# A change to a kernel

A Trainium2 kernel in raw Bass. Each change is traced through the code before it is run; then its result is given, and at the end why.

## The inputs

From the reference program:

~~~python
D_MODEL = 1024
BATCH = 1
SEQ = 512
DEPTH = 2
N_EVEN = (DEPTH + 1) // 2
N_ODD = DEPTH // 2
M_WIDTH = D_MODEL // 2
M_HEADS = 4
M_HEAD_DIM = M_WIDTH // M_HEADS
M_CONV = 4
QKV_BLOCK = 4
M_CHUNK = 64
S_WIDTH = D_MODEL // 2
S_GROUP = 16
S_GROUPS = S_WIDTH // S_GROUP
S_STATE = 64
DT_MIN = 1e-3
DT_MAX = 1e-1
IN_EVEN = 2 * M_WIDTH + S_WIDTH
MIX_EVEN = M_WIDTH + S_WIDTH
H_EXPAND = 128
H_HEADS = D_MODEL // H_EXPAND
H_WIDTH = H_HEADS * H_EXPAND
H_CHUNK = 64
IN_ODD = 4 * H_WIDTH
D_FF = -(-8 * D_MODEL // (3 * 256)) * 256
EPS = 1e-6
GRID_W = 64
CHUNK = 128
Q_BLOCK = 128
N_HEADS = 8
N_KV_HEADS = 2
HEAD_DIM = 64
GQA_GROUP = N_HEADS // N_KV_HEADS
ATTN_WIDTH = N_HEADS * HEAD_DIM
KV_WIDTH = N_KV_HEADS * HEAD_DIM
SG_HEADS = 8
SG_HEAD_DIM = 64
SG_WIDTH = SG_HEADS * SG_HEAD_DIM
MIX_WIDTH = ATTN_WIDTH + SG_WIDTH
IN_WIDTH = ATTN_WIDTH + 2 * KV_WIDTH + 2 * SG_WIDTH
D_FF_2 = 2816
CONV_W = 3
ROPE_THETA = 10000.0
_drawn_inputs = setup_inputs
def setup_inputs(seed=0):
    out = dict(first_inputs(seed))
    for name, value in second_inputs(seed + 1).items():
        if name != "x":
            out[name + "_2"] = value
    return out
def setup_inputs(seed=0):
    import zlib
    import numpy as np
    out = dict(_drawn_inputs(seed))
    spreads = {}
    factors = {'ab_conv_b': 3.871,
     'ab_a_re': 8.0,
     'ab_b_glu': 8.0,
     'c_lb_raw': 7.497,
     'q_norm_g_2': 7.096,
     'k_norm_g_2': 7.112,
     'sg_norm_g_2': 6.507,
     'sg_b_2': 3.343,
     'conv_b_2': 5.971}
    for name, (base, spread) in spreads.items():
        noise = np.random.default_rng([zlib.crc32(name.encode()), seed]).standard_normal(out[name].shape)
        drawn = base * np.exp(spread * noise) if base else spread * noise
        out[name] = __import__('jax').numpy.asarray(drawn.astype(out[name].dtype))
    for name, factor in factors.items():
        out[name] = (out[name] * factor).astype(out[name].dtype)
    return out
~~~

## The kernel

This version passes the check below. Parts that the changes do not touch are left out, as marked.

~~~python
from contextlib import ExitStack, contextmanager
import numpy as np
import concourse.bass as bass
from concourse import mybir
F32 = mybir.dt.float32
F32R = mybir.dt.float32r
ALU = mybir.AluOpType
ACT = mybir.ActivationFunctionType
AX = mybir.AxisListType
P = 128
SEQ = 512
D = 1024
KD = D // P
TT = SEQ // P
D_FF = 2816
KF = D_FF // P
# ... lines 17 to 23 stand in the diff
BY_VECTOR = tuple(u for u in range(UNITS) if u % 5 in (1, 3))
AB_ORDER = (0, 1, 2, 3, 8, 9, 10, 11, 4, 5, 6, 7)
PARTNERS = (4, 0, 1, 2, 3)
# ... lines 27 to 43 left out
GROUPS, GW, STATE = 32, 16, 64
# ... lines 45 to 48 left out
HEAD = 64
# ... lines 50 to 57 left out
def plan_rows():
    at = 0
    for name, count in (("norm", 64), ("attn_norm", 16), ("ffn_norm", 16), ("conv_w", 16), ("conv_b", 4),
                        ("mh_gain", 4), ("skip", 4), ("s5_d", 4),
                        ("b_glu", 4), ("lb_raw", 16), ("c_gain", 8), ("attn_gain", 8), ("sg_gain", 8),
# ... lines 63 to 97 left out
class Count:
    def __init__(self):
        self.seen, self.shift = {}, {}
    def __call__(self, sem, by=1):
        self.seen[sem.name] = self.seen.get(sem.name, 0) + by
        return self.now(sem)
    def now(self, sem):
        value = self.seen.get(sem.name, 0)
        return value if sem.name not in self.shift else self.shift[sem.name] + value
    @contextmanager
    def loop(self, eng, times, per):
        before = dict(self.seen)
# ... lines 110 to 118 left out
def program(nc, a):
    ctx = ExitStack()
    with ctx:
# ... lines 122 to 129 left out
        def sem(name):
            return ctx.enter_context(nc.semaphore(name))
# ... lines 132 to 144 left out
        shifted, ident, ones = lead[:, 0:2 * P], lead[:, P:2 * P], lead[:, 2 * P:3 * P]
# ... lines 146 to 164 left out
        def m(name, shape, kb, dt=F32):
            assert M0 + 1024 * kb + 4 * int(np.prod(shape[1:])) <= M1, name
            return place(name, shape, dt, at=M0 + int(1024 * kb))
# ... lines 168 to 201 left out
        s5_v = place("s5_v", [P, 16, GROUPS])
# ... lines 203 to 257 left out
        mixed = m("mixed", [P, SEQ], 44)
# ... lines 259 to 263 left out
        prob = tmp
        prob_t = [m("prob_t0", [P, TT, SEQ], 64), m("prob_t1", [P, TT, SEQ], 26),
                  hm("prob_t2", [P, TT, SEQ], 0), hm("prob_t3", [P, TT, SEQ], 16)]
        qk_sq = m("qk_sq", [P, 5, SEQ], 72)
        oa_parts = m("oa_parts", [P, 4, 2, SEQ], 72, F32R)
# ... lines 269 to 279 stand in the diff
        head_dev = small[:, 64:64 + 40]
        head_scale = small[:, 152:152 + 40]
        gate_dev = small[:, 104:104 + 32]
        top_score = small[:, 136:140]
        shift = small[:, 140:144]
        total = small[:, 192:208]
        share = small[:, 208:224]
        part_dev = small[:, 224:232]
        part_inv = small[:, 232:240]
        bank = [ctx.enter_context(nc.psum_tensor(f"bank{b}", [P, 512], F32)) for b in range(8)]
        us_dram = nc.dram_tensor("us_dram", [4 * P, STEP, CH], F32, kind="Internal").ap()
        ys_dram = nc.dram_tensor("ys_dram", [4 * P, STEP, CH], F32, kind="Internal").ap()
        bank_free = [sem(f"bank{b}_free") for b in range(8)]
# ... lines 293 to 306 left out
        inv_ready, scale_ready, pool_step, pool_part = (sem(k) for k in ("inv_ready", "scale_ready", "pool_step", "pool_part"))
# ... lines 308 to 319 left out
        qk_squared, qk_in, qk_summed, qk_rooted, qk_inverted, qk_spread, k_turned, q_turned = (
            sem(f"qk_{k}") for k in ("squared", "in", "summed", "rooted", "inverted", "spread", "k", "q"))
        qk_moved = [sem(f"qk_moved{v}") for v in range(2)]
        k_swapped, v_in, v_turned, v_copied = (sem(k) for k in ("k_swapped", "v_in", "v_turned", "v_copied"))
        vv_in, sgw_turned, sgw_copied, vv_turned, vv_copied, vv_summed, vv_rooted, vv_normal, gate_mixed, gated_ready = (
            sem(k) for k in ("vv_in", "sgw_turned", "sgw_copied", "vv_turned", "vv_copied", "vv_summed", "vv_rooted",
                             "vv_normal", "gate_mixed", "gated_ready"))
# ... lines 327 to 335 stand in the diff
            sem(f"lstm_{k}") for k in ("soft_ready", "tops_ready", "stab_ready", "low_row", "column_out", "top_out",
                                       "diag_ready", "weight_ready", "scored", "weighed"))
        num_out, num_in, var_ready, dev_ready, head_scaled, head_turned, skip_ready = (
# ... lines 339 to 342 left out
        out_turned, out_ready, out_copied, out_stored = (sem(f"out_{k}") for k in ("turned", "ready", "copied", "stored"))
# ... lines 344 to 347 left out
        parts = [["ab_in", "ab_glu", "ab_out"], ["ffn1", "ffn2"], ["c_in", "c_out"], ["ffn1", "ffn2"],
# ... lines 349 to 352 left out
        N_SLABS = sum(SIZE[s] for part in parts for s in part)
        def col(name, i=0):
            c = ROWS[name] + i
            return par[:, c:c + 1]
# ... lines 357 to 366 left out
        def load_twice(queue, landed, src, first):
            r, b = first % P, first // P
            for h in range(2):
                queue.dma_start(rows[r:r + src.shape[0], b, HEAD * h:HEAD * h + HEAD], src).then_inc(landed, 16)
# ... lines 371 to 373 left out
        def _(sp):
# ... lines 375 to 399 left out
            def pairs(w, v, at):
# ... lines 401 to 455 left out
            def ffn(i):
                pairs(a["ffn_w1"][i], a["ffn_w3"][i], 0)
# ... lines 458 to 463 left out
            def conv_ffn(i):
                pairs(a["w_up_2"][i], a["w_up_2"][i], D_FF)
# ... lines 466 to 476 left out
        def _(pool):
            n = Count()
            load_rows(pool, gains_in, a["norm_g"].rearrange("l j (k p) -> (l j k) p", p=P), ROWS["norm"])
            def add_squares(sq, ring=KD):
                n(sq_ready, 1)
                for k in range(1, KD - 1):
                    pool.wait_ge(sq_ready, n(sq_ready))
                    if k > 1:
                        pool.wait_ge(pool_step, n(pool_step))
# ... lines 486 to 507 stand in the diff
                pool.wait_ge(top_ready, n(top_ready))
                nc.gpsimd.tensor_scalar(shift[:, c:c + 1], top_score[:, c:c + 1], -1.0, head_scale[:, k:k + 1],
                                        ALU.mult, ALU.mult).then_inc(max_ready, 1)
            pool.wait_ge(raw_full[RING - 1], 16)
            for key, name in (("attn_norm_g_2", "attn_norm"), ("ffn_norm_g_2", "ffn_norm"), ("ab_conv_b", "conv_b"),
                              ("ab_mh_gain", "mh_gain"), ("ab_skip", "skip"), ("ab_d", "s5_d"), ("ab_b_glu", "b_glu"),
                              ("c_lb_raw", "lb_raw"), ("c_g_gain", "c_gain"), ("attn_out_g_2", "attn_gain"),
# ... lines 515 to 544 left out
            for i in range(2):
# ... lines 546 to 550 left out
                for h in range(8):
                    pool.dma_start(sgb[HEAD * (h % 2):HEAD * (h % 2) + HEAD, h // 2],
                                   a["sg_b_2"][i, h].partition_broadcast(HEAD)).then_inc(late_in, 16)
                pool.wait_ge(qk_in, i + 1)
                for place_, j in enumerate(PARTNERS):
                    moved = qk_moved[place_ % 2]
                    if place_ >= 2:
                        pool.wait_ge(moved, n.now(moved))
                    if place_ == 4:
                        pool.wait_ge(q_roped, 4 * i + 1)
                    for r in range(8):
                        to, at_ = (P // 8) * r, (P // 8) * (r ^ 1)
# ... lines 563 to 579 stand in the diff
            n = Count()
            at = {"slab": 0, "bank": 0}
            def take(b):
                pe.wait_ge(bank_free[b], n(bank_free[b]))
                return bank[b]
            def product(hi, lo, slabs, tiles, last=None, halfway=None, turn_at=KD // 2, each=None):
                for _ in range(tiles):
                    out = take(at["bank"] % RING)
                    kt = 0
                    for many in slabs:
                        s = at["slab"] % RING
                        pe.wait_ge(lo_done, n(lo_done))
                        for k in range(many):
                            if last and kt == sum(slabs) - 1:
                                pe.wait_ge(*last)
# ... lines 595 to 608 left out
            def products(hi, lo, slabs, tiles, last=None):
                times = tiles // RING
                per = [(lo_done, RING * len(slabs))] + [(bank_free[b], 1) for b in range(RING)]
                if times == 1:
                    product(hi, lo, slabs, RING, last)
                    return
                with n.loop(pe, times, per):
                    product(hi, lo, slabs, RING, last)
                at["slab"] += (times - 1) * RING * len(slabs)
                at["bank"] += (times - 1) * RING
            def spin(out, times):
                for _ in range(times):
                    nc.tensor.matmul(out[:, 0:P], ident, ident, start=True, stop=True)
            def open_group(hi, lo, highs=None, spins=0):
# ... lines 623 to 627 left out
                def part(k, first, last):
# ... lines 629 to 684 left out
            for t in range(TT + 1):
# ... lines 686 to 691 left out
                if t == 1:
                    pe.wait_ge(gains_in, 16 * row_dmas[gains_in])
                    nc.tensor.transpose(take(7)[:, 0:GAINS], rows[0:GAINS, 0], ident[0:GAINS, 0:GAINS]).then_inc(gains_turned, 1)
# ... lines 695 to 717 left out
            def turn_rows():
# ... lines 719 to 721 left out
                for b in range(ROW_BLOCKS):
                    r, c = block_rows(b), P * (b % 4)
                    nc.tensor.transpose(outs[b // 4][:, c:c + r], rows[0:r, b], ident[0:r, 0:r]).then_inc(par_turned, 1)
            def project():
# ... lines 726 to 729 left out
                nc.tensor.transpose(take(3)[:, 0:2 * GROUPS], s5_rows[:], ident[0:2 * GROUPS, 0:2 * GROUPS]).then_inc(s5_rows_turned, 1)
# ... lines 731 to 852 left out
            def tops(h):
                out = take(TOP_BANKS[h])
                nc.tensor.matmul(out[:], ident[0:M_HEADS, h:h + 1].to_broadcast([M_HEADS, P]), rowv[:, 3], start=True, stop=True).then_inc(top_out, 1)
# ... lines 856 to 1011 left out
            def gated(i):
# ... lines 1013 to 1044 left out
                for t in range(TT):
                    out = take(4 + t)
                    for f in range(4):
                        mm = nc.tensor.transpose(out[:, f * P:(f + 1) * P], vva[:, f, t * P:(t + 1) * P], ident)
# ... lines 1049 to 1058 left out
                def mix(j):
# ... lines 1060 to 1063 left out
                    for t in range(TT):
                        for hh in range(2):
                            mm = nc.tensor.matmul(out[HEAD * hh:HEAD * hh + HEAD, t * P:(t + 1) * P],
                                                  vv_tok[:, t, (2 * j + hh) * HEAD:(2 * j + hh + 1) * HEAD],
                                                  sgw_t[:, 2 * j + hh], start=True, stop=True)
# ... lines 1069 to 1076 left out
                def values(j, t):
                    b = VALUE_BANKS[i][j % 2]
# ... lines 1079 to 1082 left out
                    q = slice(t * P, (t + 1) * P)
                    for s in range(TT):
                        for h in (2 * j, 2 * j + 1):
                            r = HEAD * (h % 2)
                            mm = nc.tensor.matmul(out[r:r + HEAD, q], v_tok[:, s, HEAD * (h // 4):HEAD * (h // 4) + HEAD],
                                                  prob_t[h % 4][:, s, q], start=(s == 0), stop=(s == TT - 1))
                    if t == TT - 1:
                        mm.then_inc(head_done, 1)
                def turn_values():
                    out = take(5)
                    pe.wait_ge(v_in, n(v_in))
# ... lines 1094 to 1117 stand in the diff
                    if u == 1:
                        turn_values()
                    j, piece = (u - TT - 1) // (2 * TT), (u - TT - 1) % (2 * TT)
                    if j == 3:
                        values(3, piece)
                    elif j >= 0 and piece % 2:
# ... lines 1124 to 1132 stand in the diff
                first = at["bank"]
                def half(out, s, k0, k, hi, lo):
                    for w, v in ((w_hi, hi), (w_lo, hi), (w_hi, lo)):
# ... lines 1136 to 1141 left out
                for k in range(4):
                    pe.wait_ge(ua_split, n(ua_split))
# ... lines 1144 to 1148 left out
                pe.wait_ge(ua_summed, n(ua_summed))
                pe.wait_ge(oa_summed, n(oa_summed))
                for v, term in enumerate((ua_sum, oa_sum)):
# ... lines 1152 to 1155 left out
                for k in range(4):
                    pe.wait_ge(oa_split, n(oa_split))
                    for out, s in zip(outs, slots):
                        mm = half(out, s, 0, k, oa_hi, oa_lo)
                        if k == 3:
                            mm.then_inc(slab_done, 1)
                    if k == 1:
                        spreads = take(7), take((first + GROUP) % RING)
                        pe.wait_ge(inv_ready, n(inv_ready))
                        for v, out in enumerate(spreads):
                            for t in range(TT):
                                mm = nc.tensor.transpose(out[:, t * P:(t + 1) * P],
                                                         part_inv[:, TT * v + t:TT * v + t + 1].to_broadcast([P, P]), ident)
                        mm.then_inc(scale_ready, 1)
                for m_ in range(GROUP, KD):
# ... lines 1171 to 1173 left out
                    for k in range(4):
                        half(out, s, 0, k, oa_hi, oa_lo)
# ... lines 1176 to 1188 left out
            pe.wait_ge(x_ready, KD * (1 + len(parts)))
# ... lines 1190 to 1196 left out
        def _(act):
            n = Count()
            at = {"split": 0, "bank": 0}
            def split():
                if at["split"] < N_SLABS:
                    s = at["split"] % RING
                    act.wait_ge(raw_full[s], n(raw_full[s], 16))
                    nc.scalar.activation(w_hi[:, s], w_raw[:, s], ACT.Copy).then_inc(hi_done, 1)
# ... lines 1205 to 1223 left out
            def keep(k):
                act.wait_ge(x_raw_turned, k + 1)
                nc.scalar.activation(x[:, k], bank[k][:], ACT.Copy).then_inc(x_ready, 1)
                act.drain().then_inc(bank_free[k], 1)
            def high_of_normal(k):
                act.wait_ge(x_hat_turned, k + 1)
                nc.scalar.activation(h_hi[:, k], bank[4 + k % 4][:], ACT.Copy, scale=col("norm", k)).then_inc(h_high, 1)
# ... lines 1231 to 1237 left out
            def leave(y, sq, slabs, gain):
                first = at["bank"]
                load_root()
                for k in range(KD):
# ... lines 1242 to 1245 left out
                    nc.scalar.activation(sq[:, k], bank[b][:], ACT.Square).then_inc(sq_ready, 1)
                    if k < KD - 1:
                        split()
                    nc.scalar.activation(y[:, k], bank[b][:], ACT.Copy, scale=col("norm", gain + k)).then_inc(bank_free[b], 1)
# ... lines 1250 to 1256 left out
            def project():
                v = [s5_v[:, i] for i in range(16)]
                def main_in(t):
                    slab()
                    b = turned_bank()
                    nc.scalar.activation(xm[:, t], bank[b][:], ACT.Copy).then_inc(bank_free[b], 1)
# ... lines 1263 to 1302 left out
                for i in range(GROUPS // 4):
                    act.wait_ge(prep["pe_to_scalar"], n(prep["pe_to_scalar"]))
                    nc.scalar.activation(s5_in[:, 4 * i:4 * i + 4], bank[4 + i % 4][:].rearrange("p (g w) -> p g w", g=4),
                                         ACT.Copy).then_inc(bank_free[4 + i % 4], 1)
# ... lines 1307 to 1313 left out
                for j in range(STEP):
                    act.wait_ge(prep["pe_to_scalar"], n(prep["pe_to_scalar"]))
                    nc.scalar.activation(s5_conv[:, :, j], bank[5 + j % 3][:].rearrange("p (g w) -> p g w", g=GROUPS),
                                         ACT.Copy).then_inc(bank_free[5 + j % 3], 1)
# ... lines 1318 to 1327 left out
            def s5_core():
                for i in range(4):
                    act.wait_ge(s5["pe_to_scalar"], n(s5["pe_to_scalar"]))
                    nc.scalar.activation(s5_state[:, i], bank[4 + i][:].rearrange("p (g c) -> p g c", g=8),
                                         ACT.Copy).then_inc(s5["scalar_to_pe"], 1)
                for t in (2, 3):
                    gate_in(t)
                for i in range(4):
                    act.wait_ge(s5["pe_to_scalar"], n(s5["pe_to_scalar"]))
                    nc.scalar.activation(ys_step[:, 8 * i:8 * i + 8], bank[i][:].rearrange("p (g c) -> p g c", g=8),
                                         ACT.Copy).then_inc(bank_free[i], 1)
                act.drain().then_inc(ys_ready, 1)
            def lstm_gates():
# ... lines 1341 to 1347 left out
                nc.scalar.activation(r[3], r[2], ACT.Exp, scale=-1.0).then_inc(scalar_step, 1)
# ... lines 1349 to 1352 left out
            def s5_gelu():
# ... lines 1354 to 1360 left out
                for k in range(4):
# ... lines 1362 to 1364 left out
                    nc.scalar.activation(h_hi[:, k], ys[:, k], ACT.Copy).then_inc(mix_high, 1)
            def s5_glu():
                def gated_high(t):
                    act.wait_ge(mix_in, n(mix_in))
                    nc.scalar.activation(h_hi[:, 4 + t], gated_ys[:, t], ACT.Copy).then_inc(mix_high, 1)
                nc.scalar.activation(warm[:], eps[:], ACT.Sigmoid)
                for t in range(4):
                    b = GLU_BANKS[t]
                    act.wait_ge(slab_done, n(slab_done))
                    nc.scalar.activation(gate[:, t], bank[b][:], ACT.Sigmoid, bias=col("b_glu", t)).then_inc(bank_free[b], 1)
# ... lines 1375 to 1379 left out
            def lstm_heads():
# ... lines 1381 to 1406 left out
                def high(h):
                    act.wait_ge(mix_in, n(mix_in))
                    nc.scalar.activation(h_hi[:, h], lstm_v[:, h % 2], ACT.Copy).then_inc(mix_high, 1)
# ... lines 1410 to 1412 left out
                nc.scalar.activation(rowv[:, 5], rowv[:, 4], ACT.Exp, scale=-1.0).then_inc(low_row, 1)
# ... lines 1414 to 1418 left out
                for k in range(2):
                    nc.scalar.activation(xc[:, k], xc[:, k], ACT.Copy, scale=col("skip", k)).then_inc(skip_ready, 1)
                root(0)
                for k in range(2, 4):
                    nc.scalar.activation(xc[:, k], xc[:, k], ACT.Copy, scale=col("skip", k)).then_inc(skip_ready, 1)
# ... lines 1424 to 1447 left out
            def enter(gain):
                for k in range(KD):
                    act.wait_ge(x_ready, n(x_ready))
                    nc.scalar.activation(h_hi[:, k], x[:, k], ACT.Copy, scale=col(gain[0], gain[1] + k)).then_inc(h_high, 1)
                    nc.scalar.activation(sq_in[:, k], x[:, k], ACT.Square).then_inc(sq_ready, 1)
# ... lines 1453 to 1464 left out
            def c():
# ... lines 1466 to 1473 left out
                def turn(gemm, mixer):
                    if gemm:
                        sigmoid(0)
                    if mixer:
                        act.wait_ge(hgrn["pe_to_scalar"], n(hgrn["pe_to_scalar"]))
                        nc.scalar.activation(c_it[:].rearrange("p t w -> p (t w)"), bank[4][:], ACT.Copy).then_inc(bank_free[4], 1)
                        act.wait_ge(hgrn["pe_to_scalar"], n(hgrn["pe_to_scalar"]))
                        nc.scalar.activation(c_kt[:].rearrange("p t w -> p (t w)"), bank[7][:], ACT.Copy).then_inc(bank_free[7], 1)
# ... lines 1482 to 1485 left out
                    if mixer:
                        act.wait_ge(hgrn["pe_to_scalar"], n(hgrn["pe_to_scalar"]))
                        nc.scalar.activation(c_o[:], bank[5][:], ACT.Square).then_inc(hgrn["scalar_to_pe"], 1)
                    if gemm:
# ... lines 1490 to 1494 left out
                        nc.scalar.activation(tmp[:, 1], c_d[:], ACT.Exp, scale=-1.0).then_inc(hgrn["scalar_to_vector"], 1)
                        slab()
                    if mixer:
                        act.wait_ge(hgrn["pe_to_scalar"], n(hgrn["pe_to_scalar"]))
                        nc.scalar.activation(tmp[:, 2], bank[6][:], ACT.Ln, bias=eps[:, 0:1], scale=1.0 / P).then_inc(scalar_step, 1)
                        act.wait_ge(scalar_step, n(scalar_step))
                        nc.scalar.activation(tmp[:, 2], tmp[:, 2], ACT.Exp, scale=-0.5).then_inc(hgrn["scalar_to_vector"], 1)
# ... lines 1502 to 1510 left out
            def gated(i):
                if i == 0:
                    enter(("attn_norm", 0))
                for t in IN_ORDER:
# ... lines 1515 to 1524 left out
                    if t < 5:
                        nc.scalar.activation(qk_sq[:, t], bank[b][:], ACT.Square).then_inc(qk_squared, 1)
                        nc.scalar.activation(qa[:, t], bank[b][:], ACT.Copy, scale=col("q_norm" if t < 4 else "k_norm", i))\
# ... lines 1528 to 1533 left out
                    for j in {12: (0, 1), 13: (2,), 6: (3,)}.get(t, ()):
                        act.wait_ge(q_roped, n(q_roped))
                        for hh in range(2):
                            r = slice(HEAD * hh, HEAD * hh + HEAD)
                            nc.scalar.activation(q_parts[r, 2 * j + hh], qa[r, j], ACT.Copy).then_inc(q_high, 1)
                    if t == 13:
                        act.drain().then_inc(vv_in, 1)
                    if t == 6:
                        for v in range(2):
                            act.wait_ge(sgw_turned, n(sgw_turned))
                            nc.scalar.activation(sgw_t[:, 4 * v:4 * v + 4].rearrange("p h w -> p (h w)"), bank[6 + v][:],
                                                 ACT.Copy).then_inc(bank_free[6 + v], 1)
                        act.drain().then_inc(sgw_copied, 1)
                    if t == 7:
                        for v in range(TT):
                            act.wait_ge(vv_turned, n(vv_turned))
                            nc.scalar.activation(prob_t[0][:, v], bank[4 + v][:], ACT.Square)
                            nc.scalar.activation(vv_tok[:, v], bank[4 + v][:], ACT.Copy).then_inc(bank_free[4 + v], 1)
                        act.drain().then_inc(vv_copied, 1)
                    if t == 9:
                        act.wait_ge(vv_summed, n(vv_summed))
                        nc.scalar.activation(gate_dev, gate_dev, ACT.Sqrt, bias=eps[:, 0:1], scale=1.0 / HEAD).then_inc(vv_rooted, 1)
                def exps(u):
                    c = 2 * (5 * (u % TT) + u // TT // 2) + u // TT % 2
                    if u >= 4:
                        act.wait_ge(prob_turned, UNITS * i + u - 3)
                    act.wait_ge(max_ready, n(max_ready))
                    at_ = u % (4 * TT)
                    b = SCORE_BANKS[i][u % 3]
                    nc.scalar.activation(prob[:, u % 4], bank[b][:], ACT.Exp, bias=shift[:, u % 4:u % 4 + 1],
                                         scale=head_scale[:, c:c + 1], accum_out=total[:, at_:at_ + 1]).then_inc(exp_ready, 1)
                    if u >= UNITS - LOOK:
                        act.drain().then_inc(bank_free[b], 1)
                def gated_high(j):
# ... lines 1568 to 1575 stand in the diff
                for u in range(UNITS):
                    if u + 2 < UNITS:
                        exps(u + 2)
                    h, t = u // TT, u % TT
                    if u not in BY_VECTOR:
                        act.wait_ge(prob_turned, UNITS * i + u + 1)
                        nc.scalar.activation(prob_t[h % 4][:, :, t * P:(t + 1) * P],
                                             bank[6 + u % 2][:].rearrange("p (s w) -> p s w", s=TT),
                                             ACT.Copy).then_inc(bank_free[6 + u % 2], 1)
                        act.drain().then_inc(copied_by_scalar, 1)
                    if u == 1:
                        act.wait_ge(v_turned, n(v_turned))
                        nc.scalar.activation(v_tok[:].rearrange("p t w -> p (t w)"), bank[5][:], ACT.Copy).then_inc(bank_free[5], 1)
# ... lines 1589 to 1596 stand in the diff
                nc.scalar.activation(part_dev, bank[7][:, 0:2 * TT], ACT.Sqrt, bias=eps[:, 0:1], scale=1.0 / (4 * P))\
                    .then_inc(std_ready, 1)
                stay(1, ("ffn_norm", 8 * i), sq_w)
            def stay(slabs, gain, sq, ring=KD):
                if slabs > 1:
                    load_root()
                for k in range(KD):
# ... lines 1604 to 1607 left out
                    nc.scalar.activation(h_hi[:, k], x[:, k], ACT.Copy, scale=col(gain[0], gain[1] + k)).then_inc(h_high, 1)
                    if k >= ring:
                        act.wait_ge(pool_step, n.now(pool_step) + max(1, k - ring))
                    nc.scalar.activation(sq[:, k % ring], x[:, k], ACT.Square).then_inc(sq_ready, 1)
                at["bank"] += KD
                deviation()
            def conv_ffn(i):
                first = at["bank"]
                base = i * 8 * KF
                def body(j):
                    for p in range(2):
                        for v in range(2):
# ... lines 1620 to 1622 left out
                            nc.scalar.activation(tmp[:, 2 * p + v], bank[(first + 2 * p + v) % RING][:], ACT.Identity,
                                                 scale=col_at("up_conv", k + 2 * KF), bias=col_at("up_conv", k + 6 * KF))\
# ... lines 1625 to 1631 left out
                else:
                    def last(_):
                        for _ in range(RING * 3):
                            slab()
                    turns(2, RING * 3, last)
                    at["bank"] += KD
            for v, key in enumerate(("ab_a_re", "ab_a_im")):
                for h in range(2):
                    act.dma_start(s5_rows[GROUPS * v:GROUPS * v + GROUPS, HEAD * h:HEAD * h + HEAD], a[key][0]).then_inc(s5_rows_in, 16)
# ... lines 1641 to 1643 left out
            for t in range(TT):
                act.wait_ge(x_in[t], 16)
                nc.scalar.activation(x_sq[:], x_tok[:, t], ACT.Square, accum_out=x_ssq[:, t:t + 1]).then_inc(scalar_step, 1)
# ... lines 1647 to 1663 left out
            for t in range(TT):
                b = 5 + 2 * t % 4
                act.wait_ge(out_turned, n(out_turned, 2))
                nc.scalar.activation(out_tok[:, t, 512:1024], bank[b][:], ACT.Copy).then_inc(bank_free[b], 1)
                act.drain().then_inc(out_copied, 1)
        @block.vector
        def _(dve):
            n = Count()
            at = {"split": 0, "bank": 0}
            def split():
                if at["split"] < N_SLABS:
                    s = at["split"] % RING
                    dve.wait_ge(hi_done, n(hi_done))
                    nc.vector.tensor_tensor(w_lo[:, s], w_raw[:, s], w_hi[:, s].bitcast(F32), ALU.subtract).then_inc(lo_done, 1)
# ... lines 1678 to 1689 left out
            def step(ins):
                ins.then_inc(vector_step, 1)
                n(vector_step)
            def settle(s=vector_step):
                dve.wait_ge(s, n.now(s))
            def own(ins, s):
                ins.then_inc(s, 1)
                n(s)
            def flag(s):
                dve.drain().then_inc(s, 1)
# ... lines 1700 to 1708 left out
            def inverse():
                dve.wait_ge(std_ready, n(std_ready))
                nc.vector.reciprocal(inv[:], dev[:]).then_inc(inv_ready, 1)
# ... lines 1712 to 1763 left out
            def s5_prepare():
# ... lines 1765 to 1838 left out
                for m_ in (1, 2, 4):
                    def last(t):
# ... lines 1841 to 2019 left out
            def lstm_heads():
# ... lines 2021 to 2063 left out
                def scale(h):
# ... lines 2065 to 2071 left out
                def head_out(h):
                    v, b = lstm_v[:, h % 2], TURN_BANKS[h]
                    dve.wait_ge(head_turned, n(head_turned))
                    dve.wait_ge(skip_ready, h + 1)
                    stt(v, bank[b][:], col("mh_gain", h), xc[:, h], ALU.mult, ALU.add)
                    flag(bank_free[b])
                    own(nc.vector.tensor_tensor(v, v, zs[:, h], ALU.mult), mix_in)
                def head_low(h):
                    dve.wait_ge(mix_high, n(mix_high))
                    own(nc.vector.tensor_tensor(h_lo[:, h], lstm_v[:, h % 2], h_hi[:, h].bitcast(F32), ALU.subtract), h_ready)
# ... lines 2082 to 2163 left out
            def ffn(i):
                first = at["bank"]
                def body(j, before=None):
                    for p in range(2):
# ... lines 2168 to 2171 left out
                        dve.wait_ge(slab_done, n.now(slab_done))
# ... lines 2173 to 2176 left out
                        dve.wait_ge(slab_done, n.now(slab_done))
# ... lines 2178 to 2194 left out
            def c():
# ... lines 2196 to 2201 left out
                def scale_bank(t):
                    dve.wait_ge(slab_done, n.now(slab_done))
                    own(nc.vector.tensor_tensor(bank_of[t][:], bank_of[t][:], inv_all, ALU.mult), bank_scaled)
                def turn(gemm, mixer, before=None):
# ... lines 2206 to 2237 left out
                    if gemm is not None:
# ... lines 2239 to 2261 left out
                        dve.wait_ge(slab_done, n.now(slab_done))
# ... lines 2263 to 2289 left out
            def gated(i):
# ... lines 2291 to 2297 left out
                def low_of_q(j):
                    dve.wait_ge(q_high, n(q_high, 2))
# ... lines 2300 to 2312 left out
                for place_, j in enumerate(PARTNERS):
# ... lines 2314 to 2319 left out
                    if j < 4:
                        own(nc.vector.tensor_tensor(qa[:, j], qa[:, j], a_, ALU.add), q_roped)
                    else:
                        tt(qa[:, j], qa[:, j], a_, ALU.add)
                    if j == 1:
# ... lines 2325 to 2327 left out
                        own(nc.vector.tensor_tensor(qa[:, 4], qa[:, 4], bank[4][:], ALU.mult), k_turned)
# ... lines 2329 to 2344 left out
                for t in range(TT):
                    step(nc.vector.tensor_reduce(gate_dev[:, 8 * t:8 * t + 8], prob_t[0][:, t].rearrange("p (h d) -> p h d", h=8),
# ... lines 2347 to 2350 left out
                def gate_inverse():
                    dve.wait_ge(vv_rooted, n(vv_rooted))
                    settle()
                    step(nc.vector.reciprocal(gate_dev, gate_dev))
                def gate_normal(t):
                    settle()
                    tt(vv_tok[:, t].rearrange("p (h d) -> p h d", h=8), vv_tok[:, t].rearrange("p (h d) -> p h d", h=8),
                       gate_dev[:, 8 * t:8 * t + 8].unsqueeze(2).to_broadcast([P, 8, HEAD]), ALU.mult)
                    if t == TT - 1:
                        flag(vv_normal)
                def last_tile():
                    dve.wait_ge(slab_done, n(slab_done))
                    b = at["bank"] % RING
                    own(nc.vector.tensor_tensor(va[:], bank[b][:], inv_all, ALU.mult), v_in)
                    flag(bank_free[b])
                    at["bank"] += 1
                def maxima(u):
# ... lines 2368 to 2393 stand in the diff
                                                       ALU.mult, ALU.subtract), ua_split)
                for u in range(LOOK):
                    maxima(u)
# ... lines 2397 to 2403 stand in the diff
                        own(nc.vector.tensor_copy(prob_t[h % 4][:, :, t * P:(t + 1) * P],
                                                  bank[6 + u % 2][:].rearrange("p (s w) -> p s w", s=TT)), copied_by_vector)
                        flag(bank_free[6 + u % 2])
                    if u + LOOK < UNITS:
                        maxima(u + LOOK)
                    if u + 1 < TT:
# ... lines 2410 to 2417 stand in the diff
                        stt(mixed[:].rearrange("p (c w) -> p c w", c=TT), bank[5][:].rearrange("p (c w) -> p c w", c=TT),
                            col("sg_norm", 4 * i + j), sgb[:, j].unsqueeze(1).to_broadcast([P, TT, P]), ALU.mult, ALU.add)
                        settle()
                        flag(bank_free[5])
# ... lines 2422 to 2438 stand in the diff
                spare = (first + GROUP) % RING
                dve.wait_ge(std_ready, n(std_ready))
                nc.vector.reciprocal(part_inv, part_dev).then_inc(inv_ready, 1)
                flag(bank_free[7])
                dve.wait_ge(scale_ready, n(scale_ready))
                step(nc.vector.tensor_copy(inv_ua[:], bank[7][:]))
                step(nc.vector.tensor_copy(inv_oa[:], bank[spare][:]))
# ... lines 2446 to 2450 left out
                for k in range(KD):
# ... lines 2452 to 2461 left out
                    own(nc.vector.tensor_tensor(x[:, k], x[:, k], t0, ALU.add), x_ready)
# ... lines 2463 to 2469 left out
            def add_result(slabs, gain):
# ... lines 2471 to 2473 left out
                for k in range(KD):
# ... lines 2475 to 2477 left out
                    own(nc.vector.tensor_tensor(x[:, k], x[:, k], bank[b][:], ALU.add), x_ready)
# ... lines 2479 to 2487 left out
            def conv_ffn(i):
                first = at["bank"]
                base = i * 8 * KF
                def body(j, before=None):
                    for p in range(2):
                        for v in range(2):
# ... lines 2494 to 2499 left out
                            dve.wait_ge(slab_done, n.now(slab_done))
# ... lines 2501 to 2506 left out
                            ins = nc.vector.scalar_tensor_tensor(c_[:, 0:SEQ - 1], bank[b][:, 1:SEQ],
                                                                 col_at("up_conv", k + 4 * KF), c_[:, 0:SEQ - 1], ALU.mult, ALU.add)
                            if v == 0:
                                ins.then_inc(dve_for_act, 1)
# ... lines 2511 to 2586 left out
~~~

## The check

Each version is built for the chip and then run in the instruction-level simulator with its race detector on. The run must end, and the outputs must be finite and agree with the reference within bounds. A version can fail by a data race, a semaphore race, a deadlock, NaN or inf, wrong values, a read of memory that it has not written, or a refusal by the build. The simulator fills memory that was never written with NaN and refuses most reads of bytes that still belong to an earlier tile.

## Change 1, to the kernel above

~~~diff
--- before.py
+++ after.py
@@ -17,7 +17,7 @@
 EPS = 1e-6
 UNITS = 8 * TT
 MIX_AT = (4, 6, 8, 10)
-SHARE_AT = (12, 20, 28)
+HEAD_AT = (12, 20, 28)
 SCORE_BANKS = ((2, 3, 4), (0, 1, 4))
 VALUE_BANKS = ((0, 1), (2, 3))
 LOOK = 3
@@ -269,11 +269,11 @@
         oa_hi, oa_lo = oa_parts[:, :, 0], oa_parts[:, :, 1]
         ua_hi = m("ua_hi", [P, 4, SEQ], 0, F32R)
         ua_lo = m("ua_lo", [P, 4, SEQ], 8, F32R)
-        oa = m("oa", [P, SEQ], 16)
+        oa_sq = m("oa_sq", [P, SEQ], 16)
+        diag = s5_v[:].rearrange("p v g -> p (v g)").rearrange("p (b q) -> p b q", b=4)
         ua_sum = sq_sum
         oa_sum = m("oa_sum", [P, SEQ], 46)
         part_sq = m("part_sq", [P, SEQ], 54)
-        share_all = mixed
         inv_ua = m("inv_ua", [P, SEQ], 48)
         inv_oa = m("inv_oa", [P, SEQ], 50)
         sq_w = m("sq_w", [P, KD, SEQ], 18)
@@ -327,9 +327,9 @@
         score_ready, top_ready, max_ready, exp_ready, prob_turned, head_done = (
             sem(k) for k in ("score_ready", "top_ready", "max_ready", "exp_ready", "prob_turned", "head_done"))
         copied_by_scalar, copied_by_vector = sem("prob_copied_by_scalar"), sem("prob_copied_by_vector")
-        q_roped, q_high, share_ready, share_spread = (sem(k) for k in ("q_roped", "q_high", "share_ready", "share_spread"))
-        ua_high, ua_split, ua_summed, oa_ready, oa_high, oa_split, oa_squared, oa_summed = (
-            sem(k) for k in ("ua_high", "ua_split", "ua_summed", "oa_ready", "oa_high", "oa_split", "oa_squared", "oa_summed"))
+        q_roped, q_high, share_ready, diag_made, oa_added = (sem(k) for k in ("q_roped", "q_high", "share_ready", "diag_made", "oa_added"))
+        ua_high, ua_split, ua_summed, oa_high, oa_split, oa_squared, oa_summed = (
+            sem(k) for k in ("ua_high", "ua_split", "ua_summed", "oa_high", "oa_split", "oa_squared", "oa_summed"))
         laid_out, conv_done, xc_ready, value_out, gates_out, proj_out, proj_in = (
             sem(f"lstm_{k}") for k in ("laid_out", "conv_done", "xc_ready", "value_out", "gates_out", "proj_out", "proj_in"))
         soft_ready, tops_ready, stab_ready, low_row, column_out, top_out, diag_ready, weight_ready, scored, weighed = (
@@ -486,22 +486,32 @@
                     nc.gpsimd.tensor_tensor(sq_sum[:], sq[:, 0] if k == 1 else sq_sum[:], sq[:, k % ring], ALU.add)\
                         .then_inc(pool_step if k < KD - 2 else sum_ready, 1)
                 n(sq_ready, 1)
-            def add_parts(ready, parts, total, summed, squared=None):
+            def add_parts(ready, parts, total, summed):
                 for j, part in enumerate(parts):
                     pool.wait_ge(ready, n(ready))
                     square = total if j == 0 else part_sq
                     ins = nc.gpsimd.tensor_tensor(square[:], part, part, ALU.mult)
-                    done = squared or pool_part
-                    ins.then_inc(done, 1)
-                    n(done)
+                    ins.then_inc(pool_part, 1)
+                    n(pool_part)
                     if j:
-                        pool.wait_ge(done, n.now(done))
+                        pool.wait_ge(pool_part, n.now(pool_part))
                         last = nc.gpsimd.tensor_tensor(total[:], total[:], part_sq[:], ALU.add)
                         if j == len(parts) - 1:
                             last.then_inc(summed, 1)
                         else:
                             last.then_inc(pool_part, 1)
                             pool.wait_ge(pool_part, n(pool_part))
+                    yield
+            def share_diagonal(u):
+                pool.wait_ge(share_ready, n(share_ready))
+                at_ = u % (4 * TT)
+                nc.gpsimd.tensor_scalar(diag[:, u % 4], ident, share[:, at_:at_ + 1], None, ALU.mult).then_inc(diag_made, 1)
+            def add_heads():
+                for j in range(4):
+                    pool.wait_ge(oa_squared, n(oa_squared))
+                    if j:
+                        last = nc.gpsimd.tensor_tensor(oa_sum[:], oa_sum[:], oa_sq[:], ALU.add)
+                        last.then_inc(oa_summed if j == 3 else oa_added, 1)
                     yield
             def negated_top(u):
                 c, k = u % 4, 2 * (5 * (u % TT) + u // TT // 2) + u // TT % 2
@@ -563,17 +573,20 @@
                         pool.dma_start(tmp[to:to + P // 8, place_ % 4], qa[at_:at_ + P // 8, j]).then_inc(moved, 16)
                     n(moved, 16 * 8)
                 gates = add_parts(gated_ready, [ua[:, j] for j in range(4)], ua_sum, ua_summed)
-                pairs = add_parts(oa_ready, [oa[:]] * 4, oa_sum, oa_summed, oa_squared)
+                heads = add_heads()
                 for u in range(LOOK):
                     negated_top(u)
+                share_diagonal(0)
                 for u in range(UNITS):
+                    if u + 1 < UNITS:
+                        share_diagonal(u + 1)
                     if u + LOOK < UNITS:
                         negated_top(u + LOOK)
                     if u - 1 in MIX_AT:
                         next(gates)
-                    if u - 2 in SHARE_AT:
-                        next(pairs)
-                next(pairs)
+                    if u - 1 in HEAD_AT:
+                        next(heads)
+                next(heads)
                 add_squares(sq_w)
         @block.tensor
         def _(pe):
@@ -1094,24 +1107,16 @@
                     for t in range(TT):
                         mm = nc.tensor.transpose(out[:, t * P:(t + 1) * P], va[:, t * P:(t + 1) * P], ident)
                     mm.then_inc(v_turned, 1)
-                def spread_share(j):
-                    out = take(5)
-                    pe.wait_ge(share_ready, n(share_ready))
-                    for t in range(TT):
-                        for hh in range(2):
-                            c = 8 * (j % 2) + TT * hh + t
-                            mm = nc.tensor.matmul(out[HEAD * hh:HEAD * hh + HEAD, t * P:(t + 1) * P],
-                                                  share[:, c:c + 1].to_broadcast([P, HEAD]), ident, start=True, stop=True)
-                    mm.then_inc(share_spread, 1)
                 pe.wait_ge(q_turned, n(q_turned))
                 for u in range(LOOK):
                     scores(u)
                 product(h_hi, h_lo, [KD], 1)
                 for u in range(UNITS):
                     out = take(6 + u % 2)
-                    pe.wait_ge(exp_ready, n(exp_ready))
+                    pe.wait_ge(diag_made, n(diag_made))
                     for s in range(TT):
-                        mm = nc.tensor.transpose(out[:, s * P:(s + 1) * P], prob[:, u % 4, s * P:(s + 1) * P], ident)
+                        mm = nc.tensor.matmul(out[:, s * P:(s + 1) * P], prob[:, u % 4, s * P:(s + 1) * P], diag[:, u % 4],
+                                              start=True, stop=True)
                     mm.then_inc(prob_turned, 1)
                     if u + LOOK < UNITS:
                         scores(u + LOOK)
@@ -1124,9 +1129,6 @@
                         values(j, piece // 2)
                     if u in MIX_AT:
                         mix(MIX_AT.index(u))
-                    if u in SHARE_AT:
-                        spread_share(SHARE_AT.index(u))
-                spread_share(3)
                 values(3, TT - 1)
                 merge()
             def merge():
@@ -1568,8 +1570,12 @@
                     act.wait_ge(gated_ready, n(gated_ready))
                     nc.scalar.activation(ua_hi[:, j], ua[:, j], ACT.Copy, scale=col("sg_gain", 4 * i + j)).then_inc(ua_high, 1)
                 def head_high(j):
-                    act.wait_ge(oa_ready, n(oa_ready))
-                    nc.scalar.activation(oa_hi[:, j], oa[:], ACT.Copy, scale=col("attn_gain", 4 * i + j)).then_inc(oa_high, 1)
+                    b = VALUE_BANKS[i][j % 2]
+                    act.wait_ge(head_done, n(head_done))
+                    nc.scalar.activation(oa_hi[:, j], bank[b][:], ACT.Copy, scale=col("attn_gain", 4 * i + j)).then_inc(oa_high, 1)
+                    if j > 1:
+                        act.wait_ge(oa_added, n(oa_added))
+                    nc.scalar.activation(oa_sq[:] if j else oa_sum[:], bank[b][:], ACT.Square).then_inc(oa_squared, 1)
                 exps(0)
                 slab()
                 exps(1)
@@ -1589,8 +1595,8 @@
                         act.drain().then_inc(v_copied, 1)
                     if u - 3 in MIX_AT:
                         gated_high(MIX_AT.index(u - 3))
-                    if u - 2 in SHARE_AT:
-                        head_high(SHARE_AT.index(u - 2))
+                    if u - 1 in HEAD_AT:
+                        head_high(HEAD_AT.index(u - 1))
                 load_root()
                 head_high(3)
                 act.wait_ge(stat_ready, n(stat_ready))
@@ -2368,26 +2374,17 @@
                     c = u % 4
                     dve.wait_ge(score_ready, n(score_ready))
                     own(nc.vector.tensor_reduce(top_score[:, c:c + 1], bank[SCORE_BANKS[i][u % 3]][:], AX.X, ALU.max), top_ready)
-                def shares(j):
-                    b = slice(8 * (j % 2), 8 * (j % 2) + 8)
-                    dve.wait_ge(exp_ready, UNITS * i + 2 * TT * (j + 1))
-                    own(nc.vector.reciprocal(share[:, b], total[:, b]), share_ready)
-                def keep_share(j):
-                    dve.wait_ge(share_spread, n(share_spread))
-                    step(nc.vector.tensor_copy(share_all[:], bank[5][:]))
-                    flag(bank_free[5])
-                def head_out(j):
-                    dve.wait_ge(head_done, n(head_done))
-                    if j:
-                        dve.wait_ge(oa_squared, n(oa_squared))
-                    settle()
-                    b = VALUE_BANKS[i][j % 2]
-                    own(nc.vector.tensor_tensor(oa[:], bank[b][:], share_all[:], ALU.mult), oa_ready)
-                    flag(bank_free[b])
+                def shares(u):
+                    at_ = u % (4 * TT)
+                    dve.wait_ge(exp_ready, n(exp_ready))
+                    own(nc.vector.reciprocal(share[:, at_:at_ + 1], total[:, at_:at_ + 1]), share_ready)
                 def head_low(j):
                     dve.wait_ge(oa_high, n(oa_high))
-                    own(nc.vector.scalar_tensor_tensor(oa_lo[:, j], oa[:], col("attn_gain", 4 * i + j), oa_hi[:, j].bitcast(F32),
-                                                       ALU.mult, ALU.subtract), oa_split)
+                    b = VALUE_BANKS[i][j % 2]
+                    own(nc.vector.scalar_tensor_tensor(oa_lo[:, j], bank[b][:], col("attn_gain", 4 * i + j),
+                                                       oa_hi[:, j].bitcast(F32), ALU.mult, ALU.subtract), oa_split)
+                    dve.wait_ge(oa_squared, n(oa_squared))
+                    flag(bank_free[b])
                 def gated_low(j):
                     dve.wait_ge(ua_high, n(ua_high))
                     own(nc.vector.scalar_tensor_tensor(ua_lo[:, j], ua[:, j], col("sg_gain", 4 * i + j), ua_hi[:, j].bitcast(F32),
@@ -2397,7 +2394,10 @@
                 gate_inverse()
                 gate_normal(0)
                 last_tile()
+                shares(0)
                 for u in range(UNITS):
+                    if u + 1 < UNITS:
+                        shares(u + 1)
                     if u in BY_VECTOR:
                         h, t = u // TT, u % TT
                         dve.wait_ge(prob_turned, UNITS * i + u + 1)
@@ -2410,8 +2410,6 @@
                         gate_normal(u + 1)
                     if u == MIX_AT[-1] + 6:
                         split()
-                    if u + 2 in SHARE_AT:
-                        shares(SHARE_AT.index(u + 2))
                     if u - 1 in MIX_AT:
                         j = MIX_AT.index(u - 1)
                         dve.wait_ge(gate_mixed, n(gate_mixed))
@@ -2422,17 +2420,9 @@
                         own(nc.vector.tensor_tensor(ua[:, j], ua[:, j], mixed[:], ALU.mult), gated_ready)
                     if u - 5 in MIX_AT:
                         gated_low(MIX_AT.index(u - 5))
-                    if u - 1 in SHARE_AT:
-                        keep_share(SHARE_AT.index(u - 1))
-                    if u - 2 in SHARE_AT:
-                        head_out(SHARE_AT.index(u - 2))
-                    if u - 3 in SHARE_AT:
-                        head_low(SHARE_AT.index(u - 3))
-                shares(3)
-                keep_share(3)
-                head_out(3)
+                    if u - 2 in HEAD_AT:
+                        head_low(HEAD_AT.index(u - 2))
                 head_low(3)
-                n(oa_squared)
                 add_merged(("ffn_norm", 8 * i))
             def add_merged(gain):
                 first = at["bank"]
~~~

### Trace

1. The hunks, in order.
- Constants: `SHARE_AT` becomes `HEAD_AT = (12, 20, 28)`.
- Buffers: `oa` becomes `oa_sq` at 16 KiB; `diag` is a `[P, 4, 128]` view of `s5_v`; `share_all` goes.
- Semaphores: `share_spread`, `oa_ready` go; `diag_made`, `oa_added` come.
- GpSimd: `add_parts` loses `squared`; new `share_diagonal(u)` and `add_heads`, with their calls.
- TensorE: `spread_share` goes (bank 5); the transpose of `prob` becomes a matmul with `diag`, waiting on `diag_made`.
- ScalarE: `head_high` reads `bank[VALUE_BANKS[i][j % 2]]` twice, writes `oa_hi`, `oa_sum`, `oa_sq`; called at `u - 1 in HEAD_AT`.
- VectorE: `shares(u)` per unit; `keep_share`, `head_out` go; `head_low` reads the bank and frees it; the trailing `n(oa_squared)` goes.

2. Shapes and operands. `s5_v` holds 16 × 32 = 512 floats per partition, and 4 × 128 = 512. The matmul gives out[k, q] = prob[q, k] · share[q], the transposed and normalised block, 128 columns, float32 on both sides. GpSimd touches `diag`, `ident`, `share`, `oa_sum`, `oa_sq`, all in SBUF. `scalar_tensor_tensor` has one PSUM tensor input. `diag[:, u % 4]` is written by `share_diagonal(u)` before TensorE passes `diag_made`. Whether `s5_v` shares bytes with something live in `gated` is decided in lines left out.

3. Values. `total` and `share` use column `u % 16`, partition = query token of tile `t`, matching `prob[:, u % 4]`. `values` then yields normalised heads, which is what `oa` held before. The arithmetic agrees.

4. Counts per layer. `exp_ready`: 32 increments; VectorE waits in `shares(0)` and `shares(1..31)`, values 1 to 32, then 33 to 64 for i = 1. `share_ready` and `diag_made` likewise 32 each. `oa_squared`: 4 increments, GpSimd waits 4, VectorE waits 4 in `head_low`, so dropping `n(oa_squared)` is consistent. `oa_added`: j = 1, 2 increment; ScalarE waits at j = 2, 3. `head_done`: 4, now met by ScalarE. Bank 5 loses four `take(5)` and four `flag(bank_free[5])` together. All totals balance.

5. Slot reuse of `diag`. Can `share_diagonal(u)` overwrite a slot that the matmul of u − 4 still reads? `exps(u)` waits `prob_turned, UNITS * i + u - 3`, which is completion of unit u − 4; then `exp_ready` → `shares(u)` → `share_ready` → GpSimd. For u = 4 the value is 1, unit 0; for u = 31 it is 28, unit 27. That chain orders the overwrite. The same chain guards `share` and `total` column `u % 16`: `exps(16)` needs unit 12 turned, which needed `diag_made` 13, after `shares(0)` and `share_diagonal(0)`. `prob` reaches TensorE through `diag_made`, downstream of `exp_ready`.

6. Deadlock at the start? VectorE runs `last_tile()` then `shares(0)`; ScalarE runs `exps(0)`, `slab()`, `exps(1)`. TensorE issues `scores(0..2)` and `product` before its loop; GpSimd issues `negated_top(0..2)` before `share_diagonal(0)`. At VectorE u = 0, `shares(1)` needs `exps(1)`, which needs only `max_ready` 2. Whether `slab()` waits on a VectorE `split` stands in lines left out. No cycle appears in the printed lines.

7. Deadlock in the steady loop? VectorE at step u waits for `exps(u + 1)`, issued at ScalarE step u − 1; it needs `negated_top(u + 1)` from GpSimd step u − 2, which follows `share_diagonal(u - 1)` from VectorE step u − 2 and needs `maxima(u + 1)` from VectorE step u − 2. All point backwards. `next(gates)` at u = 5 waits on `gated_ready` from VectorE step 5, which needs `mix(0)` at TensorE step 4, needing `diag_made` 5 from GpSimd step 3. That resolves.

8. Heads. For j = 0, piece = u − 5, odd pieces at u = 6, 8, 10, 12, so `head_done` fires at TensorE step 12. ScalarE takes it at u = 13, GpSimd at 13, VectorE at 14. For j = 3: u = 29, 30, 31 give pieces 0 to 2, and piece 3 follows the loop. `head_high(2)` at u = 29 waits `oa_added` 1 from GpSimd step 21. `values(2, 0)` at u = 22 retakes the bank freed at VectorE step 14. No wait points forward.

9. `oa_sq` and `oa_sum`. j = 0 writes `oa_sum`; GpSimd passes `oa_squared` 1 and does nothing. j = 1 writes `oa_sq`; the add waits on value 2, covering both Squares. j = 2 overwrites `oa_sq` only after `act.wait_ge(oa_added, ...)`, and the next add waits on `oa_squared` 3, downstream of the previous add's completion. These SBUF accesses are ordered.

10. The value bank. ScalarE issues Copy with `.then_inc(oa_high, 1)`, then `ACT.Square` of the same `bank[b][:]` with `.then_inc(oa_squared, 1)`. VectorE does `dve.wait_ge(oa_high, n(oa_high))`, at once reads `bank[b][:]` in `scalar_tensor_tensor`, and only afterwards does `dve.wait_ge(oa_squared, n(oa_squared))`. Is the VectorE read ordered against the Square? For j = 0, i = 0, bank 0: `oa_high` reaches 1 at the Copy's end; the Square increments another semaphore, and waits on nothing from this VectorE read. An indirect chain is tested next.

11. Indirect order for j = 0. Before `head_low(0)` at step 14, VectorE passes `shares(15)`, needing `exps(15)`, issued at ScalarE step 13 before `head_high(0)`. `maxima(17)` needs TensorE step 14, which takes bank 6 freed for unit 12 and needs `diag_made` 15; both come from work before ScalarE's `head_high(0)`. Nothing VectorE waited on follows the Square. For j = 3 both stand after the loops: `head_high(3)` has Copy, wait on `oa_added`, Square, and `head_low(3)` starts on `oa_high` alone. The two reads of the whole bank, all 128 partitions, on two engines are unordered.

12. Is read against read a fault? The Trainium skill, "PSUM — Partial Sum Buffer", states that two engines on one bank and quadrant at once raise `PSUM_COLLISION`, ScalarE read with VectorE read included, and that colliding readers mostly get wrong data. The removed `head_out` had VectorE as the bank's only reader; the new code has two. The release itself is safe: `flag(bank_free[b])` follows the `oa_squared` wait.

13. Weighing. Counts, values, slot reuse and wait directions close. The one open fault is the unordered ScalarE Square and VectorE `scalar_tensor_tensor` on the value bank, missing an ordering on every schedule, first met at head pair 0 of layer i = 0 on bank 0. Aliasing of `s5_v` rests on lines left out and ranks below it. The forecast is a data race in the form of a PSUM bank conflict.

Verdict before the run: it fails with a data race (chance of passing: 27 in 100).

### Result

The version failed with a data race.

~~~text
PsumBankConflict: PSUM bank conflict (core 0): DVE READ(bank0) and the earlier Activation READ(bank0) both use PSUM bank 0, partitions 0-31, and nothing orders them: the earlier instruction is Activation instruction #742 and engine DVE is only synchronized with Activation instructions through #741.
Prior Instruction I-9578 : ACT Activation out=[dt.float32@oa_sum_158_set:[[512, 128], [1, 512]]] in=[dt.float32@bank0_set:[[512, 128], [1, 512]], 0, 1, 0] func=ActivationFunctionType.Square  update:S[oa_squared]++1
Current Instruction I-12336 : DVE TensorScalarPtr wait:S[oa_high]>=1 out=[dt.float32r@oa_parts_154_set+512:[[4096, 128], [1, 512]]] in=[dt.float32@bank0_set:[[512, 128], [1, 512]], dt.float32@par_57_set+156:[[640, 128], [1, 1]], dt.float32@oa_parts_154_set:[[4096, 128], [1, 512]]] op0=AluOpType.mult reverse0=False op1=AluOpType.subtract reverse1=False apply_transpose=False is_tensor_scalar_addr=False is_scalar_tensor_tensor=True is_tensor_tensor_scan=False negate_second_output=False  update:S[oa_split]++1
~~~

## Trying a fix

Steps 10 and 11 found this fault. The Activation line is instruction #742, the Square of bank0 that raises oa_squared; the DVE line waits only for oa_high >= 1, hence synchronization through #741. The oa_squared wait must precede head_low's bank read; this covers all four j values.

~~~diff
--- before.py
+++ after.py
@@ -2381,8 +2381,8 @@
                 def head_low(j):
                     dve.wait_ge(oa_high, n(oa_high))
+                    dve.wait_ge(oa_squared, n(oa_squared))
                     b = VALUE_BANKS[i][j % 2]
                     own(nc.vector.scalar_tensor_tensor(oa_lo[:, j], bank[b][:], col("attn_gain", 4 * i + j),
                                                        oa_hi[:, j].bitcast(F32), ALU.mult, ALU.subtract), oa_split)
-                    dve.wait_ge(oa_squared, n(oa_squared))
                     flag(bank_free[b])
                 def gated_low(j):
~~~

VectorE now starts its bank read after the Square completes, and the drain behind that read still releases the bank. Four waits per layer remain, so counts hold. The Square may wait for oa_added, which GpSimd raises from earlier Squares without needing head_low, so no cycle forms. The remaining risk is a fault the first one hid, chiefly bytes of s5_v shared through lines left out; a pass is more likely. Chance of passing: 82 in 100.

The patched version passed the check.

The pass confirms that the conflict is gone in the simulator and that no second fault hid behind it; the patched version was not run on a chip. The patch cures the fault for all four head pairs. It rules out the overlap of ScalarE's Square with VectorE's read of the same bank, which was illegal. It also fixes their order: VectorE may no longer read between the Copy and the Square, for example while ScalarE waits for `oa_added`. Every other part of the change stays.

One reason given before the run was too broad. GpSimd reaches its adds only after `share_diagonal` has waited on VectorE, so `oa_added` does come after earlier `head_low` calls: value 1 after `head_low(0)`, value 2 after `head_low(1)`. Those calls need only `oa_squared` 1 and 2, from Squares that wait for no `oa_added`, so no cycle forms.

## Why change 1 failed

The deciding rule comes from the Trainium skill, "PSUM — Partial Sum Buffer": two engines on one bank and quadrant at once collide, a ScalarE read against a VectorE read included. In the earlier kernel ScalarE's `head_high` read the SBUF buffer `oa`, so the printed lines gave ScalarE no read of the value bank.

A run on the chip would be harmed wherever the two reads overlap: that page reports status 1004 and wrong data for colliding readers (not run here).

The trace in hindsight. Step 10 decided it by finding the `oa_squared` wait below VectorE's bank read. Step 11 excluded an indirect order and step 12 gave the rule.

Step 11 leaves one detail unargued: that bank 6 was freed for unit 12 before ScalarE's `head_high(0)`. Unit 12 is not in `BY_VECTOR`, so ScalarE frees the bank itself at its step 12, and `head_high(0)` follows at step 13. The claim holds.

Steps 2 and 6 rested on left-out lines. The patched version keeps `diag` on `s5_v` and the `slab()` order, which settles both doubts in the simulator only.

To carry over. When a change lets two engines use one PSUM bank, list every access to that bank on each engine, reads included. Any two accesses by different engines to the same bank and quadrant must be ordered, in either direction. The wait must stand before the later access and cover the completion of the earlier one, directly or through a chain; a semaphore raised by an instruction before the earlier access does not.
